# Expert pipeline without its four-step lag between U dots and V accumulation, and routing of the second group's first tile split across the item boundary

A Trainium2 kernel in raw Bass, reviewed for correctness before it was run.

## The reference

~~~python
import jax, jax.numpy as jnp
from jax import lax
import numpy as np
D_MODEL = 1024
BATCH = 1
SEQ = 512
DEPTH = 2
DEC_BATCH = 1
DEC_SEQ = 32
PAST_LEN = 256
CHUNK = 64
MIX_WIDTH = D_MODEL
N_SB_HEADS = 8
SB_HEAD_DIM = 64
SB_WIDTH = N_SB_HEADS * SB_HEAD_DIM
SB_QBLOCK = 128
N_A_GROUPS = 8
A_GROUP_DIM = 64
A_WIDTH = N_A_GROUPS * A_GROUP_DIM
GMLP_CHUNK = 128
IN_WIDTH = 3 * SB_WIDTH + 2 * A_WIDTH
PEER_HEADS = 8
PEER_NKEYS = 128
PEER_EXPERTS = PEER_NKEYS * PEER_NKEYS
PEER_TOPK = 16
PEER_DKEY = 128
PEER_DKEY_HALF = PEER_DKEY // 2
PEER_BLOCK = 256
PLE_DIM = 256
RMS_EPS = 1e-6
kernel_name = "stickbreak_chunkmlp_peer_streaming_step"
def rmsnorm(x, g):
    xf = x.astype(jnp.float32)
    y = xf * lax.rsqrt(jnp.mean(xf * xf, axis=-1, keepdims=True) + RMS_EPS)
    return (y * g.astype(jnp.float32)).astype(x.dtype)
def stick_breaking_block(q, k, v, q_pos, k_pos):
    z = jnp.einsum('bqhd,bkhd->bhqk', q, k).astype(jnp.float32)
    mask = k_pos[None, :] < q_pos[:, None]
    log_beta = jax.nn.log_sigmoid(z)
    log_1m = jnp.where(mask, jax.nn.log_sigmoid(-z), 0.0)
    rest = lax.cumsum(log_1m, axis=3, reverse=True) - log_1m
    w = jnp.where(mask, jnp.exp(log_beta + rest), 0.0)
    return jnp.einsum('bhqk,bkhd->bqhd', w.astype(v.dtype), v)
def spatial_gate(u, v, w_s, b_s):
    B, T, G, Dg = v.shape
    L = min(T, GMLP_CHUNK)
    mask = jnp.tril(jnp.ones((L, L), dtype=bool))
    w = jnp.where(mask[None], w_s[:, :L, :L], 0.0)
    vc = v.reshape(B, T // L, L, G, Dg)
    mix = jnp.einsum('gts,bcsgd->bctgd', w, vc) + jnp.transpose(b_s[:, :L])[None, None, :, :, None]
    return u * mix.reshape(B, T, G, Dg)
def token_mixers(xn, past_k, past_v, w_in, g_sb_out, w_s, b_s, g_a_v, g_a_out, w_out):
    B, T, _ = xn.shape
    proj = xn @ w_in
    q, k, v, u_a, v_a = jnp.split(
        proj, [SB_WIDTH, 2 * SB_WIDTH, 3 * SB_WIDTH, 3 * SB_WIDTH + A_WIDTH], axis=-1)
    q = q.reshape(B, T, N_SB_HEADS, SB_HEAD_DIM) * (SB_HEAD_DIM ** -0.5)
    k = k.reshape(B, T, N_SB_HEADS, SB_HEAD_DIM)
    v = v.reshape(B, T, N_SB_HEADS, SB_HEAD_DIM)
    if past_k is None:
        k_all, v_all, P = k, v, 0
    else:
        k_all = jnp.concatenate([past_k.astype(k.dtype), k], axis=1)
        v_all = jnp.concatenate([past_v.astype(v.dtype), v], axis=1)
        P = past_k.shape[1]
    k_pos = jnp.arange(P + T)
    q_pos = P + jnp.arange(T)
    outs = []
    for qs in range(0, T, SB_QBLOCK):
        qe = min(qs + SB_QBLOCK, T)
        outs.append(stick_breaking_block(q[:, qs:qe], k_all[:, :P + qe], v_all[:, :P + qe],
                                         q_pos[qs:qe], k_pos[:P + qe]))
    o_sb = rmsnorm(jnp.concatenate(outs, axis=1), g_sb_out)
    u_a = jax.nn.gelu(u_a, approximate=False).reshape(B, T, N_A_GROUPS, A_GROUP_DIM)
    v_a = rmsnorm(jax.nn.gelu(v_a, approximate=False).reshape(B, T, N_A_GROUPS, A_GROUP_DIM), g_a_v)
    o_a = rmsnorm(spatial_gate(u_a, v_a, w_s, b_s), g_a_out)
    o = jnp.concatenate([o_sb.reshape(B, T, SB_WIDTH), o_a.reshape(B, T, A_WIDTH)], axis=-1) @ w_out
    return o, k, v, v_a
def peer_tokens(xb, w_q, sub_keys, u_tab, v_tab):
    t = xb.shape[0]
    q = (xb @ w_q).reshape(t, PEER_HEADS, 2, PEER_DKEY_HALF)
    s = jnp.einsum('thpd,hpnd->thpn', q, sub_keys).astype(jnp.float32)
    s1, i1 = lax.top_k(s[:, :, 0], PEER_TOPK)
    s2, i2 = lax.top_k(s[:, :, 1], PEER_TOPK)
    cand = (s1[..., :, None] + s2[..., None, :]).reshape(t, PEER_HEADS, PEER_TOPK * PEER_TOPK)
    cidx = (i1[..., :, None] * PEER_NKEYS + i2[..., None, :]).reshape(t, PEER_HEADS, PEER_TOPK * PEER_TOPK)
    sc, sel = lax.top_k(cand, PEER_TOPK)
    idx = jnp.take_along_axis(cidx, sel, axis=-1)
    g = jax.nn.softmax(sc, axis=-1)
    u_sel = jnp.take(u_tab, idx, axis=0)
    hid = jnp.einsum('td,thkd->thk', xb, u_sel).astype(jnp.float32)
    a = (g * jax.nn.gelu(hid, approximate=False)).astype(xb.dtype)
    return jnp.einsum('thk,thkd->td', a, jnp.take(v_tab, idx, axis=0))
def peer(x, w_q, sub_keys, u_tab, v_tab):
    B, T, D = x.shape
    n = B * T
    blk = min(PEER_BLOCK, n)
    nb = -(-n // blk)
    xf = jnp.pad(x.reshape(n, D), ((0, nb * blk - n), (0, 0))).reshape(nb, blk, D)
    out = lax.map(lambda xb: peer_tokens(xb, w_q, sub_keys, u_tab, v_tab), xf)
    return out.reshape(nb * blk, D)[:n].reshape(B, T, D)
def trunk_layer(h, p_l, past_k, past_v, g_mix, w_in, g_sb_out, w_s, b_s, g_a_v, g_a_out, w_out,
                g_ffn, w_peer_q, sub_keys, u_tab, v_tab, g_ple, w_ple_gate, b_ple_gate, w_ple):
    mix, k, v, v_a = token_mixers(rmsnorm(h, g_mix), past_k, past_v, w_in, g_sb_out,
                                  w_s, b_s, g_a_v, g_a_out, w_out)
    h = h + mix
    h = h + peer(rmsnorm(h, g_ffn), w_peer_q, sub_keys, u_tab, v_tab)
    gate = jax.nn.sigmoid(rmsnorm(h, g_ple) @ w_ple_gate + b_ple_gate)
    h = h + (p_l @ w_ple) * gate
    return h, k, v, v_a
def setup_inputs(seed: int = 0) -> dict:
    key = jax.random.key(seed)
    ks = jax.random.split(key, 26)
    nrm = lambda k, shape, scale: jax.random.normal(k, shape, jnp.float32) * scale
    gain = lambda k, shape: 1.0 + 0.05 * jax.random.normal(k, shape, jnp.float32)
    D = D_MODEL
    return {
        "x_prompt": nrm(ks[0], (BATCH, SEQ, D), 1.0),
        "x_sample": nrm(ks[1], (DEC_BATCH, DEC_SEQ, D), 1.0),
        "cache_k": nrm(ks[2], (DEPTH, DEC_BATCH, PAST_LEN, N_SB_HEADS, SB_HEAD_DIM), 1.0),
        "cache_v": nrm(ks[3], (DEPTH, DEC_BATCH, PAST_LEN, N_SB_HEADS, SB_HEAD_DIM), 1.0),
        "p_prompt": nrm(ks[4], (DEPTH, BATCH, SEQ, PLE_DIM), 1.0),
        "p_sample": nrm(ks[5], (DEPTH, DEC_BATCH, DEC_SEQ, PLE_DIM), 1.0),
        "g_mix": gain(ks[6], (DEPTH, D)),
        "w_in": nrm(ks[7], (DEPTH, D, IN_WIDTH), D ** -0.5),
        "g_sb_out": gain(ks[8], (DEPTH, N_SB_HEADS, SB_HEAD_DIM)),
        "w_spatial": nrm(ks[9], (DEPTH, N_A_GROUPS, GMLP_CHUNK, GMLP_CHUNK), GMLP_CHUNK ** -0.5),
        "b_spatial": gain(ks[10], (DEPTH, N_A_GROUPS, GMLP_CHUNK)),
        "g_a_v": gain(ks[11], (DEPTH, N_A_GROUPS, A_GROUP_DIM)),
        "g_a_out": gain(ks[12], (DEPTH, N_A_GROUPS, A_GROUP_DIM)),
        "w_out": nrm(ks[13], (DEPTH, MIX_WIDTH, D), MIX_WIDTH ** -0.5),
        "g_ffn": gain(ks[14], (DEPTH, D)),
        "w_peer_q": nrm(ks[15], (DEPTH, D, PEER_HEADS * PEER_DKEY), D ** -0.5),
        "peer_sub_keys": nrm(ks[16], (DEPTH, PEER_HEADS, 2, PEER_NKEYS, PEER_DKEY_HALF), PEER_DKEY_HALF ** -0.5),
        "peer_u": nrm(ks[17], (DEPTH, PEER_EXPERTS, D), D ** -0.5),
        "peer_v": nrm(ks[18], (DEPTH, PEER_EXPERTS, D), 0.5),
        "g_ple": gain(ks[19], (DEPTH, D)),
        "w_ple_gate": nrm(ks[20], (DEPTH, D, D), D ** -0.5),
        "b_ple_gate": nrm(ks[21], (DEPTH, D), 0.02),
        "w_ple": nrm(ks[22], (DEPTH, PLE_DIM, D), PLE_DIM ** -0.5),
        "g_final": gain(ks[23], (D,)),
    }
def reference(x_prompt, x_sample, cache_k, cache_v, p_prompt, p_sample, g_mix, w_in, g_sb_out,
              w_spatial, b_spatial, g_a_v, g_a_out, w_out, g_ffn, w_peer_q, peer_sub_keys,
              peer_u, peer_v, g_ple, w_ple_gate, b_ple_gate, w_ple, g_final):
    h_p, h_s = x_prompt, x_sample
    kp_l, vp_l, ks_l, vs_l, vas_l = [], [], [], [], []
    for l in range(DEPTH):
        lp = (g_mix[l], w_in[l], g_sb_out[l], w_spatial[l], b_spatial[l], g_a_v[l], g_a_out[l],
              w_out[l], g_ffn[l], w_peer_q[l], peer_sub_keys[l], peer_u[l], peer_v[l],
              g_ple[l], w_ple_gate[l], b_ple_gate[l], w_ple[l])
        h_p, kp, vp, _ = trunk_layer(h_p, p_prompt[l], None, None, *lp)
        h_s, ks, vs, vas = trunk_layer(h_s, p_sample[l], cache_k[l], cache_v[l], *lp)
        kp_l.append(kp); vp_l.append(vp); ks_l.append(ks); vs_l.append(vs); vas_l.append(vas)
    y_prompt = rmsnorm(h_p, g_final)
    y_sample = rmsnorm(h_s, g_final)
    new_k_prompt = jnp.stack(kp_l)
    new_v_prompt = jnp.stack(vp_l)
    new_k_sample = jnp.stack(ks_l)
    new_v_sample = jnp.stack(vs_l)
    new_chunkmlp_v_sample = jnp.stack(vas_l)
    return (y_prompt, y_sample, new_k_prompt, new_v_prompt, new_k_sample, new_v_sample, new_chunkmlp_v_sample)
_drawn_inputs = setup_inputs
def setup_inputs(seed=0):
    import zlib
    import numpy as np
    out = dict(_drawn_inputs(seed))
    spreads = {}
    factors = {'g_ple': 3.71, 'b_ple_gate': 17.479}
    for name, (base, spread) in spreads.items():
        noise = np.random.default_rng([zlib.crc32(name.encode()), seed]).standard_normal(out[name].shape)
        drawn = base * np.exp(spread * noise) if base else spread * noise
        out[name] = __import__('jax').numpy.asarray(drawn.astype(out[name].dtype))
    for name, factor in factors.items():
        out[name] = (out[name] * factor).astype(out[name].dtype)
    return out
~~~

## The kernel before

This version passed the check below.

Parts that the change does not touch are left out, as marked.

~~~python
from contextlib import ExitStack
import concourse.bass as bass
import numpy as np
from concourse import mybir
F32 = mybir.dt.float32
U32 = mybir.dt.uint32
ALU = mybir.AluOpType
ACT = mybir.ActivationFunctionType
AX_X = mybir.AxisListType.X
P = 128
D = 1024
KD = D // P
L = 2
SEQ, DEC, PAST = 512, 32, 256
NT = SEQ // P + 1
SAMPLE = NT - 1
ROWS = [P] * SAMPLE + [DEC]
GROUPS = [[0, 1], [2, 3, 4]]
GCOLS = [sum(ROWS[t] for t in g) for g in GROUPS]
H, DH = 8, 64
W = H * DH
NKEYS, EXPERTS, TOPK = 128, 128 * 128, 16
PLE = 256
EPS = 1e-6
MASKED = -1e30
BELOW = -3.0e38
NU, NV = 7, 8
NW = 2
ND = 2
QUARTER = 4
ADDED = 1
LATER = 4
GELU = 2
HALF = P // 2
IN_PARTS = ["q", "k", "v", "ua", "va"]
LAGS = {"norm": [1, 1], "k": [1, 2], "va": [1, 3], "wout": [2], "gate": [2]}
STEPS = {"halves": 4, "sums": 3, "choice": 4}
HEADS_AT_ONCE = {0: 4, 1: 2, 2: 1, 3: 1}
def heads_of(t, e):
    return range(e, e + HEADS_AT_ONCE[t])
def group_of(t):
    return 0 if t in GROUPS[0] else 1
def place(t):
    g = GROUPS[group_of(t)]
    i = g.index(t)
    return i, P * i
PASSES = {(l_, g_): GROUPS[g_] for l_ in range(L) for g_ in range(2)}
FIRST_PASS, SECOND_PASS = 0, 2
PASSES[0, FIRST_PASS] = GROUPS[0][:1]
PASSES[0, SECOND_PASS] = GROUPS[0][1:]
def second_half(j, k):
    return divmod(TOPK * j + k - LATER, TOPK)
def pass_of(l, t):
    return next(p for (l1, p), tiles in PASSES.items() if l1 == l and t in tiles)
def in_turns(*columns, behind=None):
    n = len(columns[0])
    starts = [sum((behind or [1] * len(columns))[:d]) for d in range(len(columns))]
    out = []
    for i in range(n + starts[-1]):
        for start, column in reversed(list(zip(starts, columns))):
            if 0 <= i - start < n:
                out.append(column[i - start])
    return out
def norm_stages(l, tiles, what):
    names = [(l, t, what) for t in tiles]
    return in_turns([("squares",) + x for x in names], [("scale",) + x for x in names],
                    [("turn",) + x for x in names], behind=LAGS["norm"])
def projection_stages(l, g):
    tiles = GROUPS[g]
    out = [("params", l)] if g == 0 else []
    out += norm_stages(l, tiles, "mix")
    out += [("q", l, g, b) for b in range(4)]
    out += in_turns(*([(k, l, t) for t in tiles] for k in ("k", "kt", "ktE")), behind=LAGS["k"])
    out += [("v", l, t) for t in tiles]
    return out + ([("tril", l)] if g == 0 else [])
# ... lines 76 to 80 left out
def attention_stages(l, tiles, others, rounds, tail_others=()):
# ... lines 82 to 86 left out
    for i in range(n + 3):
# ... lines 88 to 96 left out
        if 1 <= i <= n:
            out.append(("attS",) + units[i - 1])
        for late, k in ((4, "attQ"), (5, "attN"), (6, "attT")):
            if i >= late and i - late < n and ends[i - late]:
                out.append((k, l, units[i - late][1]))
    last = units[-1][1]
    if SAMPLE not in tiles:
        return out + list(tail_others) + [("attQ", l, last), ("attN", l, last), ("attT", l, last)]
    tail = [("attQ", l, last), ("samZ", l), ("attN", l, last), ("samS", l), ("attT", l, last), ("samE", l),
# ... lines 106 to 126 left out
def output_stages(l, tiles):
    outs = [(l, t, c) for c in range(2) for t in tiles]
    out = in_turns([("wout",) + x for x in outs], [("woutA",) + x for x in outs], behind=LAGS["wout"])
    return out + norm_stages(l, tiles, "ffn")
def mixer_stages(l, g):
    tiles = GROUPS[g]
    if SAMPLE in tiles:
# ... lines 134 to 141 left out
def units_of(t):
    return 2 if t == SAMPLE else H
def routing_stages(l, tiles, alone=0):
    names = [(l, t, e) for t in tiles for e in range(units_of(t))]
    out = [("score",) + x for x in names[:alone]]
    for x in names[:alone]:
        out += [(kind,) + x + (k,) for kind in STEPS for k in range(STEPS[kind])]
    names = names[alone:]
    n = len(names)
    for i in range(n + 3):
        if i < n:
            out.append(("score",) + names[i])
        for k in range(STEPS["choice"]):
            for kind, j in (("choice", i - 3), ("halves", i - 1), ("sums", i - 2)):
                if 0 <= j < n and k < STEPS[kind]:
                    out.append((kind,) + names[j] + (k,))
    if SAMPLE in tiles:
        out.insert(out.index(("score", l, SAMPLE, 0)), ("pack", l))
    return out
def embedding_stages(l, g):
# ... lines 162 to 174 left out
ITEMS = []
FIRST_ITEM = {}
# ... lines 177 to 181 left out
ITEM_COUNT = len(ITEMS)
# ... lines 183 to 186 left out
        e = LOAD[s[1] if s[0] == "part" else s[0]]
        return e[0] / 2, e[1] / 2
    if s[0] in ("attZ", "attS", "attE", "attP"):
        return tuple(x * (s[2] + 1) * HEADS_AT_ONCE[s[2]] / 2.5 for x in LOAD[s[0]])
    return LOAD.get(s[0], (0, 0))
def cost(s):
    return PE_WEIGHT * load(s)[0] + DVE_WEIGHT * load(s)[1] + STAGE_WEIGHT
def in_parts(work):
    out = []
    for s in work:
        out += [("part",) + s, s] if s[0] in IN_TWO else [s]
    return out
def beside(gathers, work):
    work = in_parts(work)
    total = sum(cost(s) for s in work)
    out, done, n = [], 0.0, 0
    for i, s in enumerate(gathers):
        out.append(s)
        while n < len(work) and done + cost(work[n]) / 2 <= total * (i + 1) / len(gathers):
            done += cost(work[n])
            out.append(work[n])
            n += 1
    return out + work[n:]
LOAD = {"squares": (0, 0.3), "scale": (0, 2), "turn": (1, 0),
        "q": (3.9, 0), "k": (6.8, 0), "kt": (0.4, 0), "ktE": (0, 0.7), "v": (6.8, 0),
        "ua": (6.8, 0), "va": (7.1, 0), "vaQ": (0, 2), "vaN": (0, 2.3),
        "attZ": (0.8, 0), "attS": (0, 0.5), "attE": (1.1, 0), "attP": (0.3, 0),
        "attQ": (0, 2), "attN": (0, 1.8), "attT": (0.5, 0),
        "samZ": (2.1, 0), "samS": (0, 2.4), "samE": (2.6, 0), "samX": (0, 1.2), "samP": (3.2, 0),
        "mix": (1, 0), "mixQ": (0, 3.4), "mixN": (0, 1.8), "mixT": (0.5, 0),
        "wout": (7.1, 0), "woutA": (0, 0.7), "pq": (3.7, 0),
        "score": (0.5, 0), "halves": (0, 0.6), "sums": (0, 0.6), "choice": (0, 0.4),
        "ple": (2.1, 0), "gate": (7.8, 0), "gateA": (0, 1.5)}
IN_TWO = ("q", "k", "v", "ua", "va", "wout", "pq", "gate")
STAGE_WEIGHT = 1.44
PE_WEIGHT = 1.0
DVE_WEIGHT = 1.17
LATE = 0.15
START = 3
def schedule():
    def gathers(item, last_item, step=0, last_step=0):
        return [("peer", j, k) for j in range(item, last_item + 1) for k in range(TOPK)
                if (item, step) <= (j, k) < (last_item, last_step)]
    def behind(item):
        return (item + 1, ADDED + 1 + LATER)
    b = [FIRST_ITEM[0, 0], FIRST_ITEM[0, 1], FIRST_ITEM[1, 0], FIRST_ITEM[1, 1], ITEM_COUNT]
    first, later = PASSES[0, FIRST_PASS], PASSES[0, SECOND_PASS]
    one_tile, next_tile = first[0], later[0]
    out = first_tile_stages(one_tile, next_tile) + query_stages(0, FIRST_PASS, range(H // 2))
    route = routing_stages(0, first, alone=1)
    at = route.index(("score", 0, 0, H // 2))
    route[at:at] = query_stages(0, FIRST_PASS, range(H // 2, H))
    one, two = (route.index(("choice", 0, 0, e, STEPS["choice"] - 1)) + 1 for e in range(2))
    out += route[:one]
    out += beside(gathers(0, 1), route[one:two])
    out += beside(gathers(1, START), route[two:])
    out += beside(gathers(START, b[1]), [("v", 0, next_tile)]
                  + attention_stages(0, later, mlp_stages(0, later) + mix_stages(0, later), H + 3)
                  + output_stages(0, later) + query_stages(0, SECOND_PASS) + routing_stages(0, later)
                  + mixer_stages(0, 1) + routing_stages(0, [2]))
    for k in (1, 2):
        l = k // 2
        own, other = k % 2, 1 - k % 2
        start, step = behind(b[k])
        late = routing_stages(l, [SAMPLE, 3] if own else [1])
        out += beside(gathers(b[k], start, 0, step), late[:int(len(late) * LATE)])
        out += beside(gathers(start, b[k + 1], step), late[int(len(late) * LATE):]
                      + embedding_stages(0, other) + mixer_stages((k + 1) // 2, other)
                      + routing_stages((k + 1) // 2, [2 if other else 0]))
    start, step = behind(b[3])
    late = routing_stages(1, [SAMPLE, 3])
    out += beside(gathers(b[3], start, 0, step), late[:int(len(late) * LATE)])
    two, step2 = behind(b[3] + H)
    three, step3 = behind(b[3] + 2 * H)
    end, step4 = behind(ITEM_COUNT)
    out += beside(gathers(start, two, step, step2), late[int(len(late) * LATE):] + embedding_stages(1, 0)
                  + embedding_products(1, 1))
    out += beside(gathers(two, three, step2, step3), embedding_tile(1, 2))
    out += beside(gathers(three, end, step3, step4), embedding_tile(1, 3))
    out += embedding_tile(1, SAMPLE)
    return out
SCHEDULE = schedule()
assert len(set(SCHEDULE)) == len(SCHEDULE)
class Signal:
    def __init__(self, sem, events):
        self.sem = sem
        self.count = {e: n + 1 for n, e in enumerate(events)}
    def after(self, event):
        return self.sem, self.count[event]
def bank_uses(s):
    k = s[0]
    if k == "turn":
        return [s + (half,) for half in range(2)]
    if k in ("q", "k", "kt", "v", "ua", "va", "attZ", "attT", "mix", "mixT", "wout", "pq", "score", "ple",
# ... lines 281 to 300 left out
USES = [u for s in SCHEDULE for u in bank_uses(s)]
RELEASES = [r for s in SCHEDULE for r in releases(s)]
RELEASED_BY = {u: who for who, u in RELEASES}
RELEASED_IN = {u: n for n, s in enumerate(SCHEDULE) for who, u in releases(s)}
HEADS_BANK = 3
QUERY_BANKS = (4, 5)
def attention_banks():
    out = {}
    for n, s in enumerate(SCHEDULE):
        if (s[0] == "attP" and s[3] == 0) or s[0] == "samP":
            out[s[1], SAMPLE if s[0] == "samP" else s[2]] = n
    return {x: (n, SCHEDULE.index(("attM",) + x)) for x, n in out.items()}
def give_banks():
    first_dot = next(n for n, s in enumerate(SCHEDULE) if s[0] == "peer")
# ... lines 315 to 325 left out
    for n, s in enumerate(SCHEDULE):
# ... lines 327 to 329 left out
        for u in bank_uses(s):
            fit = [b for b in range(6) if free_since[b] < n
                   and not (b in QUERY_BANKS and ends[u] >= first_dot)
                   and not (b == HEADS_BANK and any(n <= y and x <= ends[u] for x, y in heads.values()))]
            give(u, min(fit, key=lambda b: free_since[b]))
    last = [next(u for u in reversed(USES) if bank[u] == b) for b in QUERY_BANKS]
    return bank, before, last
BANK, TAKEN_BEFORE, LAST_IN_QUERY = give_banks()
def weight_unit(s):
    k = s[0]
    if k in IN_PARTS:
        return ("in", s[1], s[2] if k == "q" else pass_of(s[1], s[2]), IN_PARTS.index(k))
    if k == "wout":
        return (k, s[1], pass_of(s[1], s[2]), s[3])
# ... lines 344 to 354 left out
UNITS = []
LAST_STAGE = {}
for s_ in SCHEDULE:
    u_ = weight_unit(s_)
    if u_ is not None:
        if u_ not in LAST_STAGE:
            UNITS.append(u_)
        LAST_STAGE[u_] = s_
UNIT_NUMBER = {u: n for n, u in enumerate(UNITS)}
NORMS = [s[1:] for s in SCHEDULE if s[0] == "squares"]
NORM_NUMBER = {s: n for n, s in enumerate(NORMS)}
FINALS = [x for x in NORMS if x[2] == "final"]
ROUTES = [s[1:4] for s in SCHEDULE if s[0] == "choice" and s[4] == 0]
ROUTE_NUMBER = {s: n for n, s in enumerate(ROUTES)}
LAST_ROUTE = {l_: [x for x in ROUTES if x[0] == l_][-1] for l_ in range(L)}
HEAD_NORMS = [s for s in SCHEDULE if s[0] in ("vaQ", "attQ", "mixQ")]
HEAD_NORM_NUMBER = {s: n for n, s in enumerate(HEAD_NORMS)}
assert all(SCHEDULE.index((a[0][:-1] + "N",) + a[1:]) < SCHEDULE.index(b) for a, b in zip(HEAD_NORMS, HEAD_NORMS[4:]))
KS = [s for s in SCHEDULE if s[0] == "k"]
K_NUMBER = {s: n for n, s in enumerate(KS)}
HEADS = [s[1:] for s in SCHEDULE if s[0] == "attZ"]
HEAD_NUMBER = {s: n for n, s in enumerate(HEADS)}
LAST_MIX = [s[1:] for s in SCHEDULE if s[0] == "mix"][-1]
MOVES = [s[1:] for s in SCHEDULE if s[0] == "attM"]
GATES = [s[1:] for s in SCHEDULE if s[0] == "gate"]
GATE_NUMBER = {s: n for n, s in enumerate(GATES)}
def encoder(nc, i, o):
    with ExitStack() as ctx:
        def sb(name, shape, dt=F32):
            return ctx.enter_context(nc.sbuf_tensor(name, shape, dt))
        def sem(name):
            return ctx.enter_context(nc.semaphore(name))
# ... lines 387 to 452 left out
        def bank(name):
            return ctx.enter_context(nc.psum_tensor(name, [P, 512], F32))
# ... lines 455 to 457 left out
        query = ctx.enter_context(nc.psum_tensor("query", [P, D], F32))
# ... lines 459 to 502 left out
        gated = Signal(sem("gated"), of("gateA"))
        steps = [(j, s) for j in range(ITEM_COUNT) for s in range(TOPK)]
        dotted = Signal(sem("dotted"), steps)
        query_ready = Signal(sem("query_ready"), [(l, t) for l, t, e in ITEMS if e == 0])
        gelu_done = Signal(sem("gelu_done"), range(ITEM_COUNT))
        amounts_done = Signal(sem("amounts_done"), range(ITEM_COUNT))
        diag_made = Signal(sem("diag_made"), [(j, q) for j in range(ITEM_COUNT) for q in range(4)])
        added = Signal(sem("added"), steps)
        tiles_in_order = [(l, t) for l, t, e in ITEMS if e == 0]
# ... lines 512 to 532 left out
        PARAMS, PACKED = 16 * 4, 16 * 6
        def chosen(t, e):
            at = slice(e * TOPK, e * TOPK + TOPK)
            return idx_sam[:, at] if t == SAMPLE else idx[:, t, at]
        def exps(t, e):
            at = slice(e * TOPK, e * TOPK + TOPK)
            return gate_sam[:, at] if t == SAMPLE else gate[:, t, at]
        SAMPLE_PARTS = [(0, P, 2 * H * DEC), (1, DEC, H * DEC)]
        block = ctx.enter_context(nc.Block())
        @block.sync
        def _(sp_eng):
# ... lines 544 to 565 left out
            for s in SCHEDULE:
# ... lines 567 to 579 left out
                elif s[0] == "pleparams":
                    _, l, g = s
                    if (l, g) != (0, 0):
                        before = (l, 0) if g == 1 else (l - 1, 1)
                        eng.wait_ge(*gated.after((before[0], GROUPS[before[1]][-1], 1)))
                    here = SCHEDULE.index(s)
                    eng.wait_ge(*routed.after([x[1:4] for x in SCHEDULE[:here] if x[0] == "choice"][-1]))
                    eng.dma_start(b_gate[:, :], i["b_ple_gate"][l:l + 1, :]).then_inc(bias_in, 16)
                elif s[0] == "k":
# ... lines 589 to 616 left out
                u = weight_unit(s)
                if u is not None and LAST_STAGE[u] == s and UNIT_NUMBER[u] + NW < len(UNITS):
                    load_unit(UNIT_NUMBER[u] + NW)
            for n in range(2):
# ... lines 621 to 625 left out
        def _(pool):
# ... lines 627 to 648 left out
            pool.memset(hid[:, :, :], 0.0).then_inc(const_made, 1)
            def gather(table, rows, where, index, landed):
                pool.indirect_dma_start(out=rows[:, where, :], out_offset=None, in_=table,
                                        in_offset=bass.IndirectOffsetOnAxis(ap=index, axis=0))\
                    .then_inc(landed[where], 16)
            def column(j, s):
                _, t, e = ITEMS[j]
                c = e * TOPK + s
                return idx_sam[:, c:c + 1] if t == SAMPLE else idx[:, t, c:c + 1]
            def folded_column(j, s):
                _, t, e = ITEMS[j]
                c = e * TOPK + s
                return idx_sam[:, c:c + 1] if t == SAMPLE else idx_v[:, t, c:c + 1]
            for stage in SCHEDULE:
                if stage[0] == "tril":
                    pool.wait_ge(params_in, PARAMS * (stage[1] + 1))
                    pool.affine_select(out=wsT[:, :, :], in_=wsT[:, :, :], pattern=[[0, H], [1, P]],
                                       compare_op=ALU.is_ge, fill=0.0, base=0, channel_multiplier=-1)\
                        .then_inc(tril_made, 1)
                elif stage[0] == "peer":
                    _, j, k = stage
                    if j < ITEM_COUNT:
                        l, t, e = ITEMS[j]
                        if k == 0:
                            pool.wait_ge(*routed.after((l, t, e)))
                        n = j * TOPK + k
                        if n >= NU:
                            pool.wait_ge(*dotted.after(steps[n - NU]))
                        gather(i["peer_u"][l], urows, n % NU, column(j, k), u_in)
                    j, k = second_half(j, k)
                    if 0 < j <= ITEM_COUNT:
                        n = (j - 1) * TOPK + k
                        if n >= NV:
                            before = steps[n - NV]
                            pool.wait_ge(*added.after(before))
                        l = ITEMS[j - 1][0]
                        gather(i["peer_v"][l], vrows, n % NV, folded_column(j - 1, k), v_in)
        @block.scalar
        def _(act):
            chain = [0]
            def mark(ins):
                chain[0] += 1
                ins.then_inc(act_chain, 1)
            def settle():
                act.wait_ge(act_chain, chain[0])
            def from_bank(use, out, func=ACT.Copy, rows=P, cols=512, **kw):
                act.wait_ge(*products_done.after(use))
                act.activation(out, banks[BANK[use]][0:rows, 0:cols], func, **kw)\
                    .then_inc(act_read.sem, 1)
            def turned(use, l, gain, k0, out):
                act.wait_ge(*products_done.after(use))
                act.wait_ge(gains_in, 16)
                rows = out.shape[2]
# ... lines 702 to 711 left out
            for s in SCHEDULE:
# ... lines 713 to 761 left out
                elif kind in ("ua", "va"):
                    _, l, t = s
                    at = 0 if kind == "va" else W
                    if kind == "va" and t == SAMPLE and l > 0:
                        act.wait_ge(va_out, 16 * l)
                    from_bank(s, mlp[0:ROWS[t], place(t)[0], at:at + W], ACT.Gelu, rows=ROWS[t])
                elif kind in ("attZ", "samZ"):
                    if kind == "attZ":
# ... lines 770 to 772 left out
                        if n >= 2:
                            act.wait_ge(*decay_done.after(HEADS[n - 2]))
                        routes = [x[1:4] for x in SCHEDULE[:SCHEDULE.index(s)] if x[0] == "choice"]
                        if s[3] == 0 and routes:
                            act.wait_ge(*routed.after(routes[-1]))
# ... lines 778 to 790 left out
                    for _, x in parts:
                        last = act.activation(x, x, ACT.Ln, bias=1.0)
                        if x is not parts[-1][1]:
                            mark(last)
                    last.then_inc(log_done.sem, 1)
# ... lines 796 to 808 left out
                elif kind == "attM":
                    _, l, t = s
                    n = MOVES.index(s[1:])
                    act.wait_ge(*heads_done.after((l,) if t == SAMPLE else (l, t, H - HEADS_AT_ONCE[t])))
                    if n:
# ... lines 814 to 819 left out
                elif kind == "pq":
                    _, l, g, e = s
                    if e == 0:
                        for n in range(2):
                            act.wait_ge(k_out[n], 16 * len([x for x in KS if K_NUMBER[x] % 2 == n
                                                            and SCHEDULE.index(x) < SCHEDULE.index(s)]))
                    tiles = [t for t in PASSES[l, g] if t != SAMPLE]
                    out = peer_queries(l, g, e, tiles)
                    cols = out.shape[1]
                    if SAMPLE in PASSES[l, g]:
                        if e == 0:
                            act.wait_ge(blanked, l + 1)
                        at = DEC * (e // 2)
                        act.wait_ge(*products_done.after(s))
                        act.activation(apart[:, e, at:at + DEC], banks[BANK[s]][:, cols:cols + DEC], ACT.Copy)
                    from_bank(s, out, cols=cols)
                elif kind == "score":
                    _, l, t, e = s
                    n = ROUTE_NUMBER[s[1:]]
                    if n >= 2:
                        act.wait_ge(*halves_done.after(ROUTES[n - 2]))
                    from_bank(s, st[:, n % 2, :], cols=2 * NKEYS)
                elif kind == "choice" and s[4] == 0:
                    _, l, t, e, _ = s
                    n = ROUTE_NUMBER[s[1:4]]
                    act.wait_ge(*best_found.after(s[1:4]))
                    act.activation(exps(t, e), best[:, n % 2, :], ACT.Exp, bias=negm[:, n % 2:n % 2 + 1],
                                   accum_out=esum[:, t, e:e + 1]).then_inc(exps_done.sem, 1)
                elif kind == "ple":
                    _, l, t, c = s
                    if t == SAMPLE and c == 0:
                        act.wait_ge(*products_done.after(("score", l, SAMPLE, 1)))
                    from_bank(s, mlp[0:ROWS[t], place(t)[0], 512 * c:512 * c + 512], rows=ROWS[t])
                elif kind == "gate":
                    _, l, t, c = s
                    n = GATE_NUMBER[s[1:]]
                    if n >= 2:
                        act.wait_ge(*gated.after(GATES[n - 2]))
                    from_bank(s, sp[0:ROWS[t], n % 2, :], ACT.Sigmoid, rows=ROWS[t])
                elif kind == "peer":
                    _, j, k = s
                    if k == GELU and 0 < j <= ITEM_COUNT:
                        act.wait_ge(*dotted.after((j - 1, TOPK - 1)))
                        act.activation(act_hid[:, (j - 1) % 2, :], hid[:, (j - 1) % 2, :], ACT.Gelu)\
                            .then_inc(gelu_done.sem, 1)
        @block.vector
        def _(dve):
            chain = [0]
            def mark(ins):
                chain[0] += 1
                ins.then_inc(dve_chain, 1)
            def settle():
                dve.wait_ge(dve_chain, chain[0])
            def link(ins):
                mark(ins)
                settle()
            def root(y, x, scale):
                r, n = x.shape
                half = newton[0:r, 0:n]
                mark(dve.tensor_scalar(x, x, scale, EPS, ALU.mult, ALU.add))
                link(dve.scalar_tensor_tensor(out=half, in0=y, scalar=-0.5, in1=y, op0=ALU.mult, op1=ALU.mult))
                link(dve.tensor_tensor(half, half, x, ALU.mult))
                link(dve.scalar_tensor_tensor(out=y, in0=half, scalar=1.5, in1=y, op0=ALU.add, op1=ALU.mult))
            def squares_free(s):
                n = HEAD_NORM_NUMBER[s]
# ... lines 885 to 910 left out
            def fold(out, write):
                for src in range(2):
                    for dst in range(2):
                        at = slice(HALF * src, HALF * src + HALF)
                        last = write(out[HALF * dst:HALF * dst + HALF, src::2], at, slice(dst, None, 2))
                        if (src, dst) != (1, 1):
                            mark(last)
# ... lines 918 to 946 left out
            def choose(s):
# ... lines 948 to 968 left out
                else:
# ... lines 970 to 973 left out
                    if t != SAMPLE:
                        mark(last)
                        at = slice(e * TOPK, e * TOPK + TOPK)
                        last = fold(idx_v[:, t, at], lambda out, rows, cols: dve.scalar_tensor_tensor(
                            out=out, in0=part[rows, 0, cols], scalar=float(NKEYS), in1=part[rows, 1, cols],
                            op0=ALU.mult, op1=ALU.add))
# ... lines 980 to 992 left out
            def dot(j, k):
                if j == ITEM_COUNT:
                    return
                l, t, e = ITEMS[j]
# ... lines 997 to 1048 left out
            for s in SCHEDULE:
# ... lines 1050 to 1154 left out
                    l = s[1]
                    dve.wait_ge(*products_done.after(("mixT", l, SAMPLE)))
                    dve.wait_ge(va_out, 16 * (l + 1))
                    dve.memset(mlp[:, 2, :], 0.0).then_inc(blanked, 1)
                elif kind == "halves":
                    best_of_halves(s)
                elif kind == "sums":
                    best_of_sums(s)
                elif kind == "choice":
                    choose(s)
                elif kind == "gateA":
                    _, l, t, c = s
                    r = ROWS[t]
                    dve.wait_ge(*act_read.after(("gate", l, t, c)))
                    dve.wait_ge(*act_read.after(("ple", l, t, c)))
                    x = sp[0:r, GATE_NUMBER[s[1:]] % 2, :]
                    link(dve.tensor_tensor(x, x, mlp[0:r, place(t)[0], 512 * c:512 * c + 512], ALU.mult))
                    y = h[0:r, t, 512 * c:512 * c + 512]
                    dve.tensor_tensor(y, y, x, ALU.add).then_inc(gated.sem, 1)
                elif kind == "peer":
                    _, j, k = s
                    if j < ITEM_COUNT:
                        dot(j, k)
                    j, k = second_half(j, k)
                    if k == ADDED and j >= 2 and ITEMS[j - 2][2] == items_in_tile(ITEMS[j - 2][1]) - 1:
                        add_experts(j - 2)
                    if 0 < j <= ITEM_COUNT:
                        if k == 1:
                            make_amounts(j - 1)
                            make_diag(j - 1, 0)
                        elif k % QUARTER == 3 and k < TOPK - 1:
                            make_diag(j - 1, k // QUARTER + 1)
        @block.tensor
        def _(pe):
            def take(use):
                if use in TAKEN_BEFORE:
                    before = TAKEN_BEFORE[use]
                    if before[0] == "attO":
                        pe.wait_ge(*att_moved.after(before[1:]))
                    else:
                        pe.wait_ge(*bank_read[RELEASED_BY[before]].after(before))
                if use[0] == "attO":
                    return att_out
                return banks[BANK[use]]
            chain = [0]
            def rows_change(ins):
                chain[0] += 1
                ins.then_inc(pe_chain, 1)
                pe.wait_ge(pe_chain, chain[0])
            def unit(s):
                n = UNIT_NUMBER[weight_unit(s)]
                pe.wait_ge(w_in[n % NW], 16 * (n // NW + 1))
# ... lines 1207 to 1226 left out
            def by_token(s, x_cols, r, part, stop=True):
                w = unit(s)
                b = banks[BANK[s]]
                for k in blocks_now(s, part):
                    last = pe.matmul(b[0:r, :], xT[:, k, x_cols:x_cols + r], w[:, k, :],
                                     start=(k == 0), stop=(stop and k == KD - 1))
                if not part and stop:
                    last.then_inc(products_done.sem, 1)
            def by_column(s, block, cols, part, c0=0):
                w = unit(s)
                b = banks[BANK[s]]
                for k in blocks_now(s, part):
                    last = pe.matmul(b[:, 0:cols], w[:, k, P * block:P * block + P], xT[:, k, c0:c0 + cols],
                                     start=(k == 0), stop=(k == KD - 1))
                if not part:
                    last.then_inc(products_done.sem, 1)
            def add_pair(j, k):
                l, t, e = ITEMS[j]
                n, q = j * TOPK + k, k // QUARTER
                if k == 0 and e == 0 and (l, t) != tiles_in_order[0]:
                    pe.wait_ge(*experts_added.after(tiles_in_order[tiles_in_order.index((l, t)) - 1]))
                pe.wait_ge(*diag_made.after((j, q)))
                for x in range(n, n + 2):
# ... lines 1250 to 1261 left out
            for s in SCHEDULE:
# ... lines 1263 to 1287 left out
                elif kind == "attZ":
# ... lines 1289 to 1295 left out
                    for x in sorted(heads, key=lambda x: x % 2):
# ... lines 1297 to 1299 left out
                        for kb in range(t + 1):
                            at = wide * (x - e) + P * kb
                            last = pe.matmul(b[:, at:at + P], kT[lo:lo + DH, x // 2, P * kb:P * kb + P],
                                             qT[lo:lo + DH, x // 2, c0:c0 + P], start=(x == e and kb == 0),
                                             stop=False, skip_group_check=True)
                    for x in heads:
                        at = wide * (x - e) + P * t
                        last = pe.matmul(b[:, at:at + P], ident[:, :], mask[:, :], start=False, stop=(x == heads[-1]),
                                         skip_group_check=True)
                    last.then_inc(products_done.sem, 1)
                elif kind == "attE":
# ... lines 1311 to 1319 left out
                    for kb in range(1, t + 1):
                        for y in heads:
                            at = wide * (y - e)
                            rhs = x[:, at + P * kb:at + P * kb + P].unsqueeze(1).to_broadcast([P, kb, P])
                            last = pe.matmul(b[:, at:at + P * kb].rearrange("p (a n) -> p a n", a=kb), neg_ones[:, :],
                                             rhs, start=False, stop=(kb == t and y == heads[-1]),
                                             skip_group_check=True)
                    last.then_inc(decay_done.sem, 1)
                elif kind == "attP":
# ... lines 1329 to 1334 left out
                    for x in heads_of(t, e):
                        for kb in range(t + 1):
                            at = P * (t + 1) * (x - e) + P * kb
                            last = pe.matmul(att_out[:, DH * x:DH * x + DH],
                                             att[:, HEAD_NUMBER[s[1:]] % 2, at:at + P],
                                             v[:, kb, DH * x:DH * x + DH], start=(kb == 0), stop=(kb == t))
                    last.then_inc(heads_done.sem, 1)
                elif kind == "samZ":
# ... lines 1343 to 1349 left out
                    for half in range(2):
# ... lines 1351 to 1353 left out
                        for kb in range(2):
                            for e in range(half, H, 2):
                                at = (kb * H + e) * DEC
                                last = pe.matmul(b[:, at:at + DEC], kcT[lo:lo + DH, e // 2, P * kb:P * kb + P],
                                                 qT[lo:lo + DH, e // 2, c0:c0 + DEC], start=True, stop=True)
                    last.then_inc(products_done.sem, 1)
# ... lines 1360 to 1387 left out
                elif kind == "samP":
# ... lines 1389 to 1394 left out
                    for e in range(H):
                        out = att_out[0:DEC, DH * e:DH * e + DH]
                        for kb in range(2):
                            at = (kb * H + e) * DEC
                            pe.matmul(out, att[:, 0, at:at + DEC], vc[:, kb, DH * e:DH * e + DH],
                                      start=(kb == 0), stop=False)
                        last = pe.matmul(out, att[0:DEC, 1, DEC * e:DEC * e + DEC],
# ... lines 1402 to 1407 left out
                elif kind == "mix":
                    _, l, t = s
                    r, at = ROWS[t], place(t)[0]
                    pe.wait_ge(*va_normed.after(s[1:]))
                    pe.wait_ge(tril_made, l + 1)
                    b = take(s)
                    for e in range(H):
                        last = pe.matmul(b[0:r, DH * e:DH * e + DH], wsT[0:r, e, 0:r],
                                         mlp[0:r, at, DH * e:DH * e + DH], start=True, stop=True)
                    last.then_inc(products_done.sem, 1)
                elif kind == "mixT":
# ... lines 1419 to 1451 left out
                    r, c0 = ROWS[t], place(t)[1]
                    n = UNIT_NUMBER[weight_unit(s)]
                    pe.wait_ge(w_in[n % NW], 16 * (n // NW + 1))
                    pe.wait_ge(p_in, 16 * (2 * l + group_of(t) + 1))
                    pT = tokens_p(n, group_of(t))
                    w = weights[:, n % NW, 0:2 * D].rearrange("p (k n) -> p k n", k=2)
                    b = take(s)
                    for k in range(2):
                        last = pe.matmul(b[0:r, :], pT[:, k, c0:c0 + r], w[:, k, 512 * c:512 * c + 512],
                                         start=(k == 0), stop=(k == 1))
                    last.then_inc(products_done.sem, 1)
                elif kind == "gate":
                    _, l, t, c = s
                    r, c0 = ROWS[t], place(t)[1]
                    if c == 0:
                        turned_ready("ple", l, [t])
                    by_token(s, c0, r, part, stop=False)
                    if not part:
                        pe.wait_ge(bias_in, 16 * (2 * l + group_of(t) + 1))
                        pe.matmul(banks[BANK[s]][0:r, :], ones_row[0:1, 0:r], b_gate[0:1, 512 * c:512 * c + 512],
                                  start=False, stop=True).then_inc(products_done.sem, 1)
                elif kind == "peer":
                    _, j, k = s
                    j, k = second_half(j, k)
                    if k % 2 and 0 < j <= ITEM_COUNT:
                        add_pair(j - 1, k - 1)
def kernel(x_prompt, x_sample, cache_k, cache_v, p_prompt, p_sample, g_mix, w_in, g_sb_out, w_spatial,
           b_spatial, g_a_v, g_a_out, w_out, g_ffn, w_peer_q, peer_sub_keys, peer_u, peer_v, g_ple,
           w_ple_gate, b_ple_gate, w_ple, g_final):
    import concourse.bacc as bacc
    from concourse.bass_utils import run_bass_kernel_spmd
    def blocks(w, n):
        w = np.asarray(w)
        layers, k, cols = w.shape
        return w.reshape(layers, k // P, P, cols // n, n).transpose(0, 3, 2, 1, 4).reshape(layers, cols // n, P, -1)
    def by_block(g):
        return np.asarray(g).reshape(L, KD, P).transpose(2, 0, 1)
    p_all = np.concatenate([np.asarray(p_prompt)[:, 0], np.asarray(p_sample)[:, 0]], axis=1)
    g_out = np.concatenate([np.asarray(g_sb_out).reshape(L, W), np.asarray(g_a_out).reshape(L, W)], axis=1)
    arrays = {
        "x": np.concatenate([np.asarray(x_prompt)[0], np.asarray(x_sample)[0]], axis=0),
        "cache_kT": np.asarray(cache_k)[:, 0].reshape(L, PAST, 4, P).transpose(0, 3, 2, 1).reshape(L, 1, P, -1),
        "cache_v": np.asarray(cache_v)[:, 0].reshape(L, PAST, W),
        "pT": p_all.transpose(0, 2, 1).reshape(L, 2, P, SEQ + DEC).transpose(0, 2, 1, 3),
        "gains": np.stack([by_block(g_mix), by_block(g_out), by_block(g_ple)], axis=2).reshape(P, -1),
        "w_in": blocks(w_in, 512),
        "w_out": blocks(w_out, 512),
# ... lines 1499 to 1513 left out
    ins = {n: nc.dram_tensor(f"in_{n}", a.shape, F32, kind="ExternalInput").ap() for n, a in arrays.items()}
# ... lines 1515 to 1517 left out
    outs = {n: nc.dram_tensor(f"out_{n}", s, F32, kind="ExternalOutput").ap() for n, s in shapes.items()}
# ... lines 1519 to 1525 left out
~~~

## The change

The change removes the extra delay of four steps between an item's U gathers and dots and the previous item's V gathers, diagonals and accumulation, so both halves of a `peer` stage use the same `(j, k)`. The gelu moves to step 0 so that `make_amounts` can follow at step 1. Only the first head of tile 2 is now routed before the group's gathers start. The other heads, then the sample and tile 3, run in one pipelined block beside those gathers.

~~~diff
--- before.py
+++ after.py
@@ -28,10 +28,8 @@
 NW = 2
 ND = 2
 QUARTER = 4
 ADDED = 1
-LATER = 4
-GELU = 2
 HALF = P // 2
 IN_PARTS = ["q", "k", "v", "ua", "va"]
 LAGS = {"norm": [1, 1], "k": [1, 2], "va": [1, 3], "wout": [2], "gate": [2]}
 STEPS = {"halves": 4, "sums": 3, "choice": 4}
@@ -47,10 +45,8 @@
 PASSES = {(l_, g_): GROUPS[g_] for l_ in range(L) for g_ in range(2)}
 FIRST_PASS, SECOND_PASS = 0, 2
 PASSES[0, FIRST_PASS] = GROUPS[0][:1]
 PASSES[0, SECOND_PASS] = GROUPS[0][1:]
-def second_half(j, k):
-    return divmod(TOPK * j + k - LATER, TOPK)
 def pass_of(l, t):
     return next(p for (l1, p), tiles in PASSES.items() if l1 == l and t in tiles)
 def in_turns(*columns, behind=None):
     n = len(columns[0])
@@ -206,8 +202,11 @@
             done += cost(work[n])
             out.append(work[n])
             n += 1
     return out + work[n:]
+def parted(route, unit):
+    at = route.index(("choice",) + unit + (STEPS["choice"] - 1,)) + 1
+    return route[:at], route[at:]
 LOAD = {"squares": (0, 0.3), "scale": (0, 2), "turn": (1, 0),
         "q": (3.9, 0), "k": (6.8, 0), "kt": (0.4, 0), "ktE": (0, 0.7), "v": (6.8, 0),
         "ua": (6.8, 0), "va": (7.1, 0), "vaQ": (0, 2), "vaN": (0, 2.3),
         "attZ": (0.8, 0), "attS": (0, 0.5), "attE": (1.1, 0), "attP": (0.3, 0),
@@ -227,9 +226,9 @@
     def gathers(item, last_item, step=0, last_step=0):
         return [("peer", j, k) for j in range(item, last_item + 1) for k in range(TOPK)
                 if (item, step) <= (j, k) < (last_item, last_step)]
     def behind(item):
-        return (item + 1, ADDED + 1 + LATER)
+        return (item + 1, ADDED + 1)
     b = [FIRST_ITEM[0, 0], FIRST_ITEM[0, 1], FIRST_ITEM[1, 0], FIRST_ITEM[1, 1], ITEM_COUNT]
     first, later = PASSES[0, FIRST_PASS], PASSES[0, SECOND_PASS]
     one_tile, next_tile = first[0], later[0]
     out = first_tile_stages(one_tile, next_tile) + query_stages(0, FIRST_PASS, range(H // 2))
@@ -239,23 +238,27 @@
     one, two = (route.index(("choice", 0, 0, e, STEPS["choice"] - 1)) + 1 for e in range(2))
     out += route[:one]
     out += beside(gathers(0, 1), route[one:two])
     out += beside(gathers(1, START), route[two:])
-    out += beside(gathers(START, b[1]), [("v", 0, next_tile)]
+    first_unit, late = parted(routing_stages(0, [2, SAMPLE, 3], alone=1), (0, 2, 0))
+    out += beside(gathers(START, b[1]),
+                  [("v", 0, next_tile)]
                   + attention_stages(0, later, mlp_stages(0, later) + mix_stages(0, later), H + 3)
                   + output_stages(0, later) + query_stages(0, SECOND_PASS) + routing_stages(0, later)
-                  + mixer_stages(0, 1) + routing_stages(0, [2]))
+                  + mixer_stages(0, 1) + first_unit)
     for k in (1, 2):
         l = k // 2
         own, other = k % 2, 1 - k % 2
         start, step = behind(b[k])
-        late = routing_stages(l, [SAMPLE, 3] if own else [1])
+        if not own:
+            late = routing_stages(l, [1])
+            next_unit, next_late = parted(routing_stages(1, [2, SAMPLE, 3], alone=1), (1, 2, 0))
         out += beside(gathers(b[k], start, 0, step), late[:int(len(late) * LATE)])
         out += beside(gathers(start, b[k + 1], step), late[int(len(late) * LATE):]
                       + embedding_stages(0, other) + mixer_stages((k + 1) // 2, other)
-                      + routing_stages((k + 1) // 2, [2 if other else 0]))
+                      + (routing_stages(1, [0]) if own else next_unit))
     start, step = behind(b[3])
-    late = routing_stages(1, [SAMPLE, 3])
+    late = next_late
     out += beside(gathers(b[3], start, 0, step), late[:int(len(late) * LATE)])
     two, step2 = behind(b[3] + H)
     three, step3 = behind(b[3] + 2 * H)
     end, step4 = behind(ITEM_COUNT)
@@ -674,9 +677,8 @@
                         n = j * TOPK + k
                         if n >= NU:
                             pool.wait_ge(*dotted.after(steps[n - NU]))
                         gather(i["peer_u"][l], urows, n % NU, column(j, k), u_in)
-                    j, k = second_half(j, k)
                     if 0 < j <= ITEM_COUNT:
                         n = (j - 1) * TOPK + k
                         if n >= NV:
                             before = steps[n - NV]
@@ -857,9 +859,9 @@
                         act.wait_ge(*gated.after(GATES[n - 2]))
                     from_bank(s, sp[0:ROWS[t], n % 2, :], ACT.Sigmoid, rows=ROWS[t])
                 elif kind == "peer":
                     _, j, k = s
-                    if k == GELU and 0 < j <= ITEM_COUNT:
+                    if k == 0 and 0 < j <= ITEM_COUNT:
                         act.wait_ge(*dotted.after((j - 1, TOPK - 1)))
                         act.activation(act_hid[:, (j - 1) % 2, :], hid[:, (j - 1) % 2, :], ACT.Gelu)\
                             .then_inc(gelu_done.sem, 1)
         @block.vector
@@ -1174,9 +1176,8 @@
                 elif kind == "peer":
                     _, j, k = s
                     if j < ITEM_COUNT:
                         dot(j, k)
-                    j, k = second_half(j, k)
                     if k == ADDED and j >= 2 and ITEMS[j - 2][2] == items_in_tile(ITEMS[j - 2][1]) - 1:
                         add_experts(j - 2)
                     if 0 < j <= ITEM_COUNT:
                         if k == 1:
@@ -1471,9 +1472,8 @@
                         pe.matmul(banks[BANK[s]][0:r, :], ones_row[0:1, 0:r], b_gate[0:1, 512 * c:512 * c + 512],
                                   start=False, stop=True).then_inc(products_done.sem, 1)
                 elif kind == "peer":
                     _, j, k = s
-                    j, k = second_half(j, k)
                     if k % 2 and 0 < j <= ITEM_COUNT:
                         add_pair(j - 1, k - 1)
 def kernel(x_prompt, x_sample, cache_k, cache_v, p_prompt, p_sample, g_mix, w_in, g_sb_out, w_spatial,
            b_spatial, g_a_v, g_a_out, w_out, g_ffn, w_peer_q, peer_sub_keys, peer_u, peer_v, g_ple,
~~~

## The check

The check is the build for the chip, then a run in the instruction-level simulator with its race detector on. The run must end, and the outputs must be finite and agree with the reference within bounds. The ways it can end:

A. it passes
B. a data race: two accesses to the same memory (SBUF, PSUM or DRAM) that nothing orders, a PSUM bank conflict among them
C. a semaphore race: a wait that different increments can meet, or an increment or clear that is not ordered with a wait and can change what the wait sees
D. deadlock or hang: instructions wait on each other for ever, whether the build finds the cycle, the simulator stops, or the run times out
E. NaN or inf turns up in an output or on the way
F. wrong values: finite, but they differ from the reference by more than the check allows
G. a read of memory that was never written or still holds another tile's data, or an access out of bounds
H. the build refuses the kernel: no space, an operand or instruction that the hardware rules do not allow, or a check of the builder such as low-precision accumulation
I. the chip stops the program with an error

## The review, before the run

**Gelu, amounts and diagonals.**
- ACT at `(j, 0)` waits on `dotted.after((j - 1, TOPK - 1))`, which comes from DVE stage `(j-1, 15)`. DVE calls `make_amounts(j - 1)` at `(j, 1)`, one stage after the gelu.
- `hid` has two slots. `dot(j, 0)` reuses the slot read by gelu(j-2). That gelu ran at `(j-1, 0)` and fed DVE at `(j-1, 1)`, so the reuse is ordered.
- Rewriting `act_hid` waits for the dots of item j-1. `make_amounts(j-3)` at `(j-2, 1)` precedes those on DVE.
- Diagonals are made at k = 1, 3, 7, 11 and consumed from k = 1, 5, 9, 13. With two quarters in flight, quarter 2 at k = 7 needs the adds of k = 1 and 3, and quarter 3 at k = 11 needs those of k = 5 and 7. All are earlier stages.

**V rows and Pool.** The V gather at `(j, k)` waits on `added.after(steps[n - NV])`. At k = 8 that is `(j-1, 0)`, added in PE stage `(j, 1)`. At k = 0 it is `(j-2, 8)`, added at `(j-1, 9)`. The U gather precedes the V gather within a stage and needs a dot seven steps back. Pool waited for `routed` of item j-1 one item earlier, so `idx_v` is ready. No wait points forward.

**Accumulator hand-over.** `add_experts(j - 2)` runs at `(j, 1)` after `dot(j, 1)`. `add_pair(j-1, 0)` in the same stage waits on `experts_added` and `diag_made`. DVE needs only `added` of `(j-2, 15)`, from `(j-1, 15)`, so there is no cycle. The new `behind` gives `(item + 1, 2)`, just past that add, so the embedding stages still follow it. The last stages are `(ITEM_COUNT, 0..15)` and `(ITEM_COUNT + 1, 0..1)`. The final one performs the last `add_experts`, and the guards on j hold.

**Routing deadlines, the place that deserves the least trust.** DVE deadlocks if a unit's last `choice` is scheduled after its item's first `peer` stage.
- `late` has 17·12 + 1 = 205 stages, so 30 go beside 18 gathers. Their total cost is about 62.1. The last choice of head 1 is the 25th, with midpoint cost about 50.9. It fits once 62.1·(i+1)/18 ≥ 50.9, that is after gather index 14. Item +1 starts at index 16, so one further gather stands between them. Both layers share this count.
- Head 2 needs seven more stages (cost about 14.3) before index 14 of the next run. Each later head needs about 24.6 per 16 gathers, or 1.54 per gather. Late routing alone leaves about 358 over 128 gathers in the last section, 2.8 per gather. In layer 0 there is far more work over 270 gathers.
- Tile 3 in the last section needs about 213 cost by index 110 of 128. At least 307 is placed by then.
- Removing seven heads from the end of the first long section delays its other work. Tile 1's first choice sits near cost 238 of roughly 1018. It must precede gather 80 of 208, where about 391 is placed.

**Shared buffers of routing.** Tile 2's scores still precede the embedding and the next mixer, which may overwrite query storage. `pack` is inserted before the sample's first score. `attZ` and `pleparams` wait on the last earlier choice, whose unit is complete by then. `LAST_ROUTE` stays tile 3's last head. Choosing a tile's later heads while its first ones are gathered already happens for tile 0, on disjoint columns of `idx`, `idx_v`, `gate` and `esum`.

**Banks and weights.** Score banks are released in their own stage. Weight users keep their relative order, so two weight slots suffice as before.

**Uniqueness, names, numerics.** Every unit appears once, so the assertion holds. The visible uses of `LATER`, `GELU` and `second_half` are all removed. The order of the sums is unchanged.

The remaining doubt is in hidden lines: the `query` writer, `pack` and the body of `make_amounts`.

Chances: A 0.83, B 0.05, C 0.01, D 0.06, E 0.005, F 0.02, G 0.01, H 0.01, I 0.005.
Forecast: A

## The result

The version passed the check.

## An earlier try

An earlier version of this change deadlocked:

~~~text
DeadlockException: Deadlock detected!
simulate(): machine quiescent with 18 timeline(s) still parked — deadlock:
  core 0 I-11600: parked on SemWait { wait: SyncWait { sync_type: semaphore, id: 160, ant_name: Some("exps_done"), wait_mode: sem_ge_imm, wait_value: Some(4), wait_reg: None }, receive_overhead_ns: 7 }
  core 0 I-11602: parked on DeviceAcquire { device: Engine { engine: DVE, component: WAIT_STAGE }, role: OTHER, parts: DeviceParts { mask: 65535, mode: 0 } }
  core 0 I-11603: parked on DeviceAcquire { device: Engine { engine: DVE, component: WAIT_STAGE }, role: OTHER, parts: DeviceParts { mask: 65535, mode: 0 } }
  core 0 I-11605: parked on DeviceAcquire { device: Engine { engine: DVE, component: WAIT_STAGE }, role: OTHER, parts: DeviceParts { mask: 65535, mode: 0 } }
  core 0 I-11607: parked on DeviceAcquire { device: Engine { engine: DVE, component: WAIT_STAGE }, role: OTHER, parts: DeviceParts { mask: 65535, mode: 0 } }
  core 0 I-11609: parked on DeviceAcquire { device: Engine { engine: DVE, component: WAIT_STAGE }, role: OTHER, parts: DeviceParts { mask: 65535, mode: 0 } }
[cut]
~~~

From that version to this one:

~~~diff
--- before.py
+++ after.py
@@ -197,23 +197,18 @@
     total = sum(cost(s) for s in work)
     out, done, n = [], 0.0, 0
     for i, s in enumerate(gathers):
         out.append(s)
         while n < len(work) and done + cost(work[n]) / 2 <= total * (i + 1) / len(gathers):
             done += cost(work[n])
             out.append(work[n])
             n += 1
     return out + work[n:]
-def woven(long, short):
-    out = []
-    for i, s in enumerate(long):
-        out += short[len(short) * i // len(long):len(short) * (i + 1) // len(long)] + [s]
-    return out
 def parted(route, unit):
     at = route.index(("choice",) + unit + (STEPS["choice"] - 1,)) + 1
     return route[:at], route[at:]
 LOAD = {"squares": (0, 0.3), "scale": (0, 2), "turn": (1, 0),
         "q": (3.9, 0), "k": (6.8, 0), "kt": (0.4, 0), "ktE": (0, 0.7), "v": (6.8, 0),
         "ua": (6.8, 0), "va": (7.1, 0), "vaQ": (0, 2), "vaN": (0, 2.3),
         "attZ": (0.8, 0), "attS": (0, 0.5), "attE": (1.1, 0), "attP": (0.3, 0),
         "attQ": (0, 2), "attN": (0, 1.8), "attT": (0.5, 0),
         "samZ": (2.1, 0), "samS": (0, 2.4), "samE": (2.6, 0), "samX": (0, 1.2), "samP": (3.2, 0),
@@ -237,22 +232,23 @@
     first, later = PASSES[0, FIRST_PASS], PASSES[0, SECOND_PASS]
     one_tile, next_tile = first[0], later[0]
     out = first_tile_stages(one_tile, next_tile) + query_stages(0, FIRST_PASS, range(H // 2))
     route = routing_stages(0, first, alone=1)
     at = route.index(("score", 0, 0, H // 2))
     route[at:at] = query_stages(0, FIRST_PASS, range(H // 2, H))
     one, two = (route.index(("choice", 0, 0, e, STEPS["choice"] - 1)) + 1 for e in range(2))
     out += route[:one]
     out += beside(gathers(0, 1), route[one:two])
-    out += beside(gathers(1, START), woven(route[two:], [("v", 0, next_tile)] + mlp_stages(0, later)))
+    out += beside(gathers(1, START), route[two:])
     first_unit, late = parted(routing_stages(0, [2, SAMPLE, 3], alone=1), (0, 2, 0))
     out += beside(gathers(START, b[1]),
-                  attention_stages(0, later, mix_stages(0, later), H + 3)
+                  [("v", 0, next_tile)]
+                  + attention_stages(0, later, mlp_stages(0, later) + mix_stages(0, later), H + 3)
                   + output_stages(0, later) + query_stages(0, SECOND_PASS) + routing_stages(0, later)
                   + mixer_stages(0, 1) + first_unit)
     for k in (1, 2):
         l = k // 2
         own, other = k % 2, 1 - k % 2
         start, step = behind(b[k])
         if not own:
             late = routing_stages(l, [1])
             next_unit, next_late = parted(routing_stages(1, [2, SAMPLE, 3], alone=1), (1, 2, 0))
~~~

## Which parts matter

Each of these was run through the same check:

- the change without its part at lines 32 to 33 (from `LATER = 4`) of the kernel before: passed the check

## Why

The change is a reordering. The engines walk one `SCHEDULE`, so the main risk is a wait on something that stands later in another engine's order. The places below are ranked by that risk.

**Routing deadline.** In code order, Pool's `pool.wait_ge(*routed.after((l, t, e)))` stands at `("peer", item, 0)`. The last `choice` step of that unit must stand earlier on DVE. If it stood later, Pool would wait for that choice, and DVE would reach the item's dots first and wait for rows that Pool never fetched.

- `late` now begins with head 1 of tile 2, the unit of the second item. It has 17·12 + 1 = 205 stages, and `late[:int(len(late) * LATE)]` is 30 of them.
- The new `return (item + 1, ADDED + 1)` gives 16 + 2 = 18 gathers. The 25th stage, head 1's last choice, has midpoint cost about 50.9 of about 62.1. It is placed after gather index 14, and the second item starts at index 16.
- With the old `ADDED + 1 + LATER` there would be 22 gathers. The choice would then fall after index 18, past the deadline. With this `LATE`, the later routing therefore needs the shorter `behind` (arithmetic only; not run).

**Gelu before amounts.** ACT runs the gelu under `if k == 0 and 0 < j <= ITEM_COUNT:` and DVE calls `make_amounts(j - 1)` under `if k == 1:`. Keeping step 2 for the gelu without the lag would put it behind the amounts. Any ACT stage between steps 1 and 2 that needs later DVE work, such as the `best_found` wait of a `choice`, could then close a cycle. The body of `make_amounts` is left out, so this is likely rather than proven (not run).

**V rows and diagonals.** The V gather waits on `added.after(before)`, eight steps back. That add stands in an earlier PE stage. Diagonal quarters are made at k = 1, 3, 7 and 11 and first used at k = 1, 5, 9 and 13. Pool, ACT, DVE and PE now share one `(j, k)`. Removing `second_half` from only one of Pool, DVE and PE would have shifted that engine four steps against the others (not run).

**Accumulator.** `add_experts(j - 2)` is called at `(j, 1)`. The last add of item j-2 is in PE stage `(j-1, 15)`, and the next tile's first add comes in PE stage `(j, 1)`. `behind` stops just past that point, so the embedding stages follow the add.

**Waits on the last choice.** `attZ` and `pleparams` wait for the unit of the last `choice` stage before them. In the new lists, complete routing lists precede the embedding and mixer stages, so that unit is finished.

**The earlier try.** It had the same lag-free pipeline and the same `parted` routing. It also wove `[("v", 0, next_tile)] + mlp_stages(0, later)` into `route[two:]` beside `gathers(1, START)`, and it deadlocked. DVE was parked on `exps_done` at 4. If that signal counts in `ROUTES` order, its declaration being left out, this is head 3 of tile 0, inside the woven region. ACT issues that exp at the unit's `choice` step 0, and a DVE stage that waits for it should stand no earlier; the wait itself is in lines left out. If so, ACT stood still at or before that exp in its own stream. What held ACT is in the cut part of the message.

Putting `v` and the MLP back into the section from `START` was the whole difference, and that version passes. So the deadlock came with the weave. Removing the lag and splitting the routing pass the check without it.

**What stays open.** The part-out run covers only lines 32 to 33. It shows that the constants `LATER` and `GELU` do no harm when kept, since nothing printed uses them after the change. No run takes out the shorter `behind`, the gelu step or `parted` one at a time. The exact cycle of the earlier try is not settled.

## On a chip

The pass does not show that the shorter pipeline is faster on a chip, and no chip run is shown. The Trainium skill's page "ScalarE: Activation LUTs" puts gelu and exp in separate table sets, with about 2.7 µs for each switch, so the new place of the gelu may change the number of switches. Whether the simulator models that cost is shown nowhere.

## The review in hindsight

The forecast was right. The step that decided it was the routing deadline: 30 stages beside 18 gathers, head 1's last choice after gather index 14, and the second item at index 16. Of the routing deadlines that the review counted, this one has the least room. It rests on the shortened `behind`, and the review used the new count of 18 rather than the old 22. The trace of gelu, amounts, diagonals and V rows by stage number was also sound.

There is one real gap. The review did not recount the section `beside(gathers(1, START), route[two:])`. Its text is unchanged, but for items 0 and 1 the gelu now lands two steps earlier, and the V gathers, amounts, diagonals and adds four steps earlier. The earlier try stopped on `exps_done`, apparently in that section, where it wove the `v` and MLP stages among the choices. Counting it would have closed a piece of routing interleaved with gathers that the review left open.

The review also did not say that the shorter `behind` is needed by the later routing.

## What to carry to other kernels

When engines walk one static schedule, check a reordering by listing each wait and confirming that its producer stands earlier in the producer's own stream, with real positions for any list that is interleaved by cost. The earlier try shows that weaving more work into a stretch of interleaved stages can deadlock even where the same pipeline passes the check without the weave. When a pipeline lag is removed, recount every user of the shifted index, and every interleaved section, those whose text did not change included.
